# A change to a kernel

A Trainium2 kernel in Tile. Each change is traced through the code before it is run; then its result is given, and at the end why.

## The inputs

From the reference program:

~~~python
D_MODEL = 1024
BATCH = 1
SEQ = 128
DEPTH = 2
DEC_BATCH = 1
DEC_SEQ = 512
PAST_LEN = 128
GRID_W = 64
N_HEADS = 8
N_KV_HEADS = 2
HEAD_DIM = 64
Q_W = N_HEADS * HEAD_DIM
KV_W = N_KV_HEADS * HEAD_DIM
AXIS_DIM = HEAD_DIM // 2
ROPE_THETA = 10000.0
Q_BLOCK = 128
CONV_W = 512
CONV_K = 31
POOL_W = 512
POOL_GROUPS = 4
POOL_GC = POOL_W // POOL_GROUPS
POOL_WINDOWS = (2, 4, 8, 16)
SGU_W = 512
SGU_GROUPS = 4
SGU_GC = SGU_W // SGU_GROUPS
SGU_CHUNK = 128
BRANCH_W = 512
N_BRANCH = 4
D_FF = 4 * D_MODEL
IN_W = Q_W + 2 * KV_W + 2 * CONV_W + POOL_W + 2 * SGU_W
EPS = 1e-6
kernel_name = "hybrid_diffusion_prefix_trunk_step"
_drawn_inputs = setup_inputs
def setup_inputs(seed: int = 0) -> dict:
    key = jax.random.key(seed)
    ks = jax.random.split(key, 32)
    f32 = jnp.float32
    def nrm(k, shape, scale):
        return jax.random.normal(k, shape, f32) * scale
    D = D_MODEL
    return {
        'x_prompt': nrm(ks[0], (BATCH, SEQ, D), 1.0),
        'x_sample': nrm(ks[1], (DEC_BATCH, DEC_SEQ, D), 1.0),
        'cache_k': nrm(ks[2], (DEC_BATCH, DEPTH, PAST_LEN, N_KV_HEADS, HEAD_DIM), 1.0),
        'cache_v': nrm(ks[3], (DEC_BATCH, DEPTH, PAST_LEN, N_KV_HEADS, HEAD_DIM), 1.0),
        'c': nrm(ks[4], (DEC_BATCH, D), 1.0),
        'c_ctx': nrm(ks[5], (D,), 1.0),
        'w_mod': nrm(ks[6], (DEPTH, D, 6 * D), 0.5 * D ** -0.5),
        'b_mod': nrm(ks[7], (DEPTH, 6 * D), 0.01),
        'norm1_g': 1.0 + nrm(ks[8], (DEPTH, D), 0.05),
        'w_in': nrm(ks[9], (DEPTH, D, IN_W), D ** -0.5),
        'q_norm_g': 1.0 + nrm(ks[10], (DEPTH, HEAD_DIM), 0.05),
        'k_norm_g': 1.0 + nrm(ks[11], (DEPTH, HEAD_DIM), 0.05),
        'conv_w': nrm(ks[12], (DEPTH, CONV_K, CONV_W), CONV_K ** -0.5),
        'conv_b': nrm(ks[13], (DEPTH, CONV_W), 0.01),
        'conv_ln_g': 1.0 + nrm(ks[14], (DEPTH, CONV_W), 0.05),
        'conv_ln_b': nrm(ks[15], (DEPTH, CONV_W), 0.01),
        'pool_w': nrm(ks[16], (DEPTH, POOL_GROUPS, POOL_GC, POOL_GC), POOL_GC ** -0.5),
        'pool_scale': 1.0 + nrm(ks[17], (DEPTH, POOL_W), 0.05),
        'sgu_norm_g': 1.0 + nrm(ks[18], (DEPTH, SGU_W), 0.05),
        'sgu_w': nrm(ks[19], (DEPTH, SGU_GROUPS, SGU_CHUNK, SGU_CHUNK), SGU_CHUNK ** -0.5),
        'sgu_b': 1.0 + nrm(ks[20], (DEPTH, SGU_GROUPS, SGU_CHUNK), 0.01),
        'w_branch': nrm(ks[21], (DEPTH, N_BRANCH, BRANCH_W, D), BRANCH_W ** -0.5),
        'w_gate': nrm(ks[22], (DEPTH, D, N_BRANCH * D), D ** -0.5),
        'b_gate': nrm(ks[23], (DEPTH, N_BRANCH * D), 0.01),
        'w_out': nrm(ks[24], (DEPTH, D, D), D ** -0.5),
        'norm2_g': 1.0 + nrm(ks[25], (DEPTH, D), 0.05),
        'w_mlp_in': nrm(ks[26], (DEPTH, D, D_FF), D ** -0.5),
        'w_mlp_out': nrm(ks[27], (DEPTH, D_FF, D), D_FF ** -0.5),
        'final_norm_g': 1.0 + nrm(ks[28], (D,), 0.05),
    }
def setup_inputs(seed=0):
    import zlib
    import numpy as np
    out = dict(_drawn_inputs(seed))
    spreads = {}
    factors = {'cache_k': 8.0,
     'cache_v': 8.0,
     'q_norm_g': 8.0,
     'conv_b': 8.0,
     'conv_ln_g': 7.008,
     'conv_ln_b': 8.0,
     'pool_scale': 5.563,
     'sgu_norm_g': 7.077,
     'sgu_b': 8.0,
     'b_gate': 8.0}
    for name, (base, spread) in spreads.items():
        noise = np.random.default_rng([zlib.crc32(name.encode()), seed]).standard_normal(out[name].shape)
        drawn = base * np.exp(spread * noise) if base else spread * noise
        out[name] = __import__('jax').numpy.asarray(drawn.astype(out[name].dtype))
    for name, factor in factors.items():
        out[name] = (out[name] * factor).astype(out[name].dtype)
    return out
~~~

## The kernel

This version passes the check below.

~~~python
from contextlib import ExitStack, contextmanager
import numpy as np
import concourse.bass as bass
import concourse.tile as tile
from concourse import mybir
from concourse._compat import with_exitstack
F32 = mybir.dt.float32
F32R = mybir.dt.float32r
AF = mybir.ActivationFunctionType
ALU = mybir.AluOpType
AX = mybir.AxisListType
P = 128
D = 1024
KC = D // P
DEPTH = 2
SEQ = 128
LAT = 512
T = SEQ + LAT
TH = T // 2
PAST = 128
NH, NKV, HD = 8, 2, 64
HE = HD // 2
CONV_W, CONV_K = 512, 31
PADC = CONV_K // 2
CB = PADC + SEQ + PADC + LAT + PADC
CO = SEQ + PADC + LAT
NG = 4
WINDOWS = (2, 4, 8, 16)
PP = 8
PB = PP + SEQ + PP + LAT + PP
DFF = 4096
EPS = 1e-6
GRID_W = 64
CONV_LATER = 6000
DMA_AHEAD = 4
FILL = 1.4
TCARGS = dict(schedule_with_timeline_sim=True)
SEGS = ((0, SEQ, 1), (SEQ, T, 0))
HALVES = ((0, TH), (TH, T))
P0 = 512 - TH
BR_ORDER = (0, 3, 2, 1)
def _order():
    r = [("q", i) for i in range(4)] + [("k", 0), ("v", 0)] + [("a", i) for i in range(8)]
    gate = lambda b: [("g", b, m) for m in range(8)]
    branch = lambda b: [("b", b, m) for m in range(4)]
    r += gate(0) + [("sv", i) for i in range(4)] + branch(0) + [("u", i) for i in range(4)]
    r += gate(3) + [("p", i) for i in range(4)] + branch(3)
    r += gate(2) + branch(2) + gate(1) + branch(1)
    r += [("o", m) for m in range(8)] + [("i", 0, j) for j in range(8)]
    for b in range(4):
        if b < 3:
            r += [("i", b + 1, j) for j in range(8)]
        r += [("f", b, m) for m in range(8)]
    return r
ORDER = _order()
NS = len(ORDER)
C_BMOD, C_N1, C_N2, C_BG = 0, 48, 56, 64
C_CW, C_CB, C_LG, C_LB, C_PS = 96, 220, 224, 228, 232
C_QE, C_QO, C_KG, C_KS, C_FG = 236, 237, 238, 239, 240
NC = 248
def _f(x):
    return x.bitcast(F32)
def _run(g):
    try:
        while True:
            next(g)
    except StopIteration as e:
        return e.value
def _weave(main, other, ratio):
    live, due = [main, other], 0.0
    while live:
        due += ratio
        while main in live and (due >= 1 or other not in live):
            due -= 1
            if next(main, StopIteration) is StopIteration:
                live.remove(main)
        if other in live and next(other, StopIteration) is StopIteration:
            live.remove(other)
@with_exitstack
def trunk(ctx, tc, a, o):
    nc = tc.nc
    vec, act, pool, pe, sp = nc.vector, nc.scalar, nc.gpsimd, nc.tensor, nc.sync
    uid = [0]
    def nm(s):
        uid[0] += 1
        return f"{s}{uid[0]}"
    def opened(name):
        return tc.tile_pool(name=name, bufs=1, reuse_waits="tile")
    cst = ctx.enter_context(tc.tile_pool(name="cst", bufs=1))
    wp = ctx.enter_context(tc.tile_pool(name="wp", bufs=1))
    hp = ctx.enter_context(tc.tile_pool(name="hp", bufs=1))
    sm = ctx.enter_context(tc.tile_pool(name="sm", bufs=1))
    ctx.enter_context(tc.manual_schedule(engines={mybir.EngineType.PE, mybir.EngineType.SP}))
    def maker(p, tag, bufs, width):
        def mk(n=width, dt=F32, base=tag):
            return p.tile([P, n], dt, tag=tag, bufs=bufs, padded_shape=[P, width], name=nm(base))
        return mk
    hslot = maker(hp, "h", 16, T)
    gx = maker(hp, "gx", 8, T)
    tmp = maker(hp, "tmp", 6, CB)
    acc = []
    @contextmanager
    def banks(**bufs):
        with tc.tile_pool(name=nm("acc"), bufs=1, space=bass.MemoryType.PSUM, reuse_waits="tile") as p:
            acc.append((p, bufs))
            yield
            acc.pop()
    def psum(tag):
        p, bufs = acc[-1]
        return p.tile([P, 512 if tag in ("pt", "po") else 1024], F32, tag=tag, bufs=bufs[tag], name=nm(tag))
    def small(n, dt=F32, bufs=16):
        return sm.tile([P, n], dt, tag=f"sm{n}", bufs=bufs, name=nm("sm"))
    def const(n, name, dt=F32):
        return cst.tile([P, n], dt, tag=name, name=name)
    @contextmanager
    def later(n):
        save = tc.cur_priority
        tc.cur_priority = save + n
        yield
        tc.cur_priority = save
    ident, ones_d, ones_c, ones_q, ones_k = (const(P, n) for n in ("ident", "ones_d", "ones_c", "ones_q", "ones_k"))
    pfix = const(NG * 32, "pfix")
    epsc = const(4, "epsc")
    cvec = const(2 * KC, "cvec")
    silu = const(KC * 32, "silu")
    modc = [const(96, f"mod{l}") for l in range(DEPTH)]
    lcol = [const(NC, f"cols{l}") for l in range(DEPTH)]
    bgh = const(32, "bgh")
    cw = const(4 * CONV_K, "cw")
    sp.dma_start(out=cvec, in_=a["cvec"])
    x = [gx(base="x") for _ in range(KC)]
    for c in range(KC):
        pool.dma_start(out=x[c], in_=a["x"][c])
    for l in range(DEPTH):
        pool.dma_start(out=lcol[l], in_=a["cols"][l])
    for t, n in ((ident, "ident"), (ones_q, "ones_q"), (ones_k, "ones_k"), (pfix, "pfix")):
        pool.dma_start(out=t, in_=a[n])
    for n, e in enumerate((EPS, HD * EPS)):
        vec.memset(epsc[:, n:n + 1], e)
    eps1, eps_q = (epsc[:, n:n + 1] for n in range(2))
    vec.memset(ones_d, 1.0 / D)
    vec.memset(ones_c, 1.0 / CONV_W)
    vec.memset(silu, 0.0)
    sv3 = silu.rearrange("p (k m) -> p k m", m=32)
    th, t2 = small(2 * KC), small(2 * KC)
    act.activation(th, cvec, AF.Tanh, scale=0.5)
    vec.scalar_tensor_tensor(t2, th, 1.0, cvec, ALU.add, ALU.mult)
    vec.tensor_scalar(sv3[:, :, 0:2], t2.rearrange("p (k s) -> p k s", s=2), 0.5, None, ALU.mult)
    qd = [tc.dram_tile([NH, 4, HE, T], F32, name=f"qd{l}") for l in range(DEPTH)]
    kd = [tc.dram_tile([2, P, T], F32, name=f"kd{l}") for l in range(DEPTH)]
    xd = tc.dram_tile([KC, P, T], F32, name="xd")
    order = [(l, s) for l in range(DEPTH) for s in range(NS)]
    nxt = {"dma": 0, "split": 0, "use": 0}
    raws, ready = {}, {}
    split_on = [vec]
    def raw_tile():
        return wp.tile([P, 1024], F32, tag="raw", bufs=3, name=nm("raw"))
    def split(src, mk, n, eng=None, mkl=None):
        h, lo = mk(n, F32R, "h"), (mkl or mk)(n, F32R, "l")
        act.activation(h, src, AF.Copy)
        (eng or vec).tensor_tensor(lo, src, _f(h), ALU.subtract)
        return h, lo
    wh_, wl_ = maker(wp, "wh", 3, 1024), maker(wp, "wl", 3, 1024)
    def advance(i):
        last = len(order) - 1
        while nxt["dma"] <= min(i + DMA_AHEAD, last):
            l, s = order[nxt["dma"]]
            r = raw_tile()
            sp.dma_start(out=r, in_=a["slabs"][l, s])
            raws[nxt["dma"]] = r
            nxt["dma"] += 1
        while nxt["split"] <= min(i + 2, last):
            n = nxt["split"]
            ready[n] = split(raws.pop(n), wh_, 1024, split_on[0], wl_)
            nxt["split"] += 1
    def use(*key):
        i = nxt["use"]
        assert ORDER[order[i][1]] == key, (key, ORDER[order[i][1]])
        nxt["use"] += 1
        advance(i)
        return tuple(w.rearrange("p (k c) -> p k c", c=P) for w in ready.pop(i))
    def step(v, w, kk, xk, first, last):
        (wh, wl), (xh, xl) = w, xk
        for pi, (w_, x_) in enumerate(((wh, xh), (wh, xl), (wl, xh))):
            for c0, c1 in HALVES:
                pe.matmul(v[:, c0:c1], w_[:, kk, :], x_[:, c0:c1], start=first and pi == 0, stop=last and pi == 2)
    def mtile(w, acts, k0=0):
        v = psum("ps")[:, P0:P0 + T]
        for k, xk in enumerate(acts):
            step(v, w, k0 + k, xk, k == 0, k == len(acts) - 1)
            yield
        return v
    def mtiles(keys, acts):
        vs = [psum(t)[:, P0:P0 + T] for t in ("ps", "ps", "sc")]
        ws = [use(*key) for key in keys]
        for k, xk in enumerate(acts):
            for v, w in zip(vs, ws):
                step(v, w, k, xk, k == 0, k == len(acts) - 1)
            yield
        return vs
    def mm3(dst, w, xk, first, last):
        (wh, wl), (xh, xl) = w, xk
        pe.matmul(dst, wh, xh, start=first, stop=False)
        pe.matmul(dst, wh, xl, start=False, stop=False)
        pe.matmul(dst, wl, xh, start=False, stop=last)
    def rstd_from(v, n, eps_t, eps, mk):
        r, u = mk(n, F32, "r"), mk(n, F32, "u")
        act.activation(r, v, AF.Abs_reciprocal_sqrt, bias=eps_t)
        vec.scalar_tensor_tensor(u, r, -0.5, r, ALU.mult, ALU.mult)
        vec.scalar_tensor_tensor(u, v, eps, u, ALU.add, ALU.mult)
        vec.scalar_tensor_tensor(r, u, 1.5, r, ALU.add, ALU.mult)
        return r
    def colsum(ones, src, n=T):
        hn = (n + 1) // 2
        v = psum("sc")[:, 512 - hn:512 - hn + n]
        for c0, c1 in ((0, hn), (hn, n)):
            pe.matmul(v[:, c0:c1], ones, src[:, c0:c1], start=True, stop=True)
        return v
    def sumsq(acc, xk, n, mk):
        q = mk(n, F32, "sq")
        act.activation(q, xk, AF.Square)
        if acc is None:
            return q
        vec.tensor_tensor(acc, acc, q, ALU.add)
        return acc
    def mod3(l, v):
        return modc[l].rearrange("p (v c s) -> p v c s", v=6, s=2)[:, v]
    def mod_steps(l, g):
        loads = [(k, j) for k in range(KC) for j in range(2)]
        got = {}
        def fetch(n):
            if n < len(loads):
                k, j = loads[n]
                got[n] = raw_tile()
                sp.dma_start(out=got[n], in_=a["w_mod"][l, k * P:(k + 1) * P, (2 * g + j) * D:(2 * g + j + 1) * D])
        fetch(0)
        yield
        t = psum("pt")
        for n, (k, j) in enumerate(loads):
            fetch(n + 1)
            r = got.pop(n)
            for hh in range(2):
                q = 2 * j + hh
                pe.matmul(t[32 * q:32 * q + 32], sv3[:, k, :], r[:, hh * 512:(hh + 1) * 512], start=k == 0, stop=k == KC - 1)
            yield
        rows = tmp(512)
        act.activation(rows, t, AF.Copy)
        yield
        tr = psum("pt")
        for nb in range(4):
            pe.transpose(tr[:, nb * P:(nb + 1) * P], rows[:, nb * P:(nb + 1) * P], ident)
        tv = tr.rearrange("p (n q m) -> p q n m", q=4, m=32)
        bm = lcol[l][:, C_BMOD:C_BMOD + 48].rearrange("p (v c) -> p v c", v=6)
        for q in range(4):
            v, c0 = 2 * g + q // 2, (q % 2) * 4
            vec.tensor_tensor(mod3(l, v)[:, c0:c0 + 4, :], tv[:, q, :, 0:2],
                              bm[:, v, c0:c0 + 4, None].to_broadcast([P, 4, 2]), ALU.add)
        yield
    side = []
    def tick():
        while side:
            if next(side[0], StopIteration) is not StopIteration:
                return
            side.pop(0)
    def flush():
        while side:
            tick()
    def scale_of(l, v, cg):
        s3 = small(2 * KC).rearrange("p (c s) -> p c s", s=2)
        vec.scalar_tensor_tensor(s3, mod3(l, v), 1.0, lcol[l][:, cg:cg + KC, None].to_broadcast([P, KC, 2]), ALU.add, ALU.mult)
        return s3
    def normed(ss, av, bv):
        r = rstd_from(colsum(ones_d, ss), T, eps1, EPS, tmp)
        out = []
        for c in range(KC):
            h0 = tmp(T)
            h, lo = hslot(T, F32R), hslot(T, F32R)
            for c0, c1, s in SEGS:
                vec.scalar_tensor_tensor(h0[:, c0:c1], x[c][:, c0:c1], av[:, c, s:s + 1], r[:, c0:c1], ALU.mult, ALU.mult)
            for c0, c1, s in SEGS:
                act.activation(h[:, c0:c1], h0[:, c0:c1], AF.Identity, bias=bv[:, c, s:s + 1])
            for c0, c1, s in SEGS:
                vec.scalar_tensor_tensor(lo[:, c0:c1], h0[:, c0:c1], bv[:, c, s:s + 1], _f(h)[:, c0:c1], ALU.add, ALU.subtract)
            out.append((h, lo))
        return out
    def qk(l, h, ap):
        lc = lcol[l]
        pt_ = maker(ap, "p", 6, T)
        rC, rS = gx(), gx()
        pool.dma_start(out=rC, in_=a["rope"][0])
        pool.dma_start(out=rS, in_=a["rope"][1])
        pr, sq = {}, {}
        def take_q(i, v):
            grp, e = divmod(i, 2)
            pr[i] = tmp(T)
            act.activation(pr[i], v, AF.Copy, scale=lc[:, (C_QE, C_QO)[e]:(C_QE, C_QO)[e] + 1])
            sq[grp] = sumsq(sq.get(grp), v, T, pt_)
        def rope_q(grp):
            r = rstd_from(colsum(ones_q, sq[grp]), T, eps_q, HD * EPS, pt_)
            cr, sr = gx(), gx()
            vec.tensor_tensor(cr, rC, r, ALU.mult)
            vec.tensor_tensor(sr, rS, r, ALU.mult)
            for e in range(2):
                m1, m2 = gx(), gx()
                vec.tensor_tensor(m1, pr[2 * grp], (cr, sr)[e], ALU.mult)
                vec.tensor_tensor(m2, pr[2 * grp + 1], (sr, cr)[e], ALU.mult)
                vec.tensor_tensor(m1, m1, m2, (ALU.subtract, ALU.add)[e])
                for part, y in enumerate(split(m1, pt_, T)):
                    pool.dma_start(out=qd[l][4 * grp:4 * grp + 4, 2 * part + e], in_=_f(y))
        for i, v in enumerate((yield from mtiles([("q", 0), ("q", 1), ("q", 2)], h))):
            take_q(i, v)
        v = yield from mtile(use("q", 3), h)
        take_q(3, v)
        rope_q(0)
        v = yield from mtile(use("k", 0), h)
        kp, kq = tmp(T), tmp(T)
        ss = sumsq(None, v, T, pt_)
        act.activation(kp, v, AF.Copy)
        rope_q(1)
        v = yield from mtile(use("v", 0), h)
        r = rstd_from(colsum(ones_k, ss), T, eps1, EPS, pt_)
        vec.tensor_tensor(kp, kp, r, ALU.mult)
        for b in range(2):
            pool.dma_start(out=kq[64 * b:64 * b + 64], in_=kp[64 - 64 * b:128 - 64 * b])
        vec.scalar_tensor_tensor(kp, kp, lc[:, C_KG:C_KG + 1], rC, ALU.mult, ALU.mult)
        pool.dma_start(out=o["nk"][l], in_=kp[:, 0:SEQ])
        vec.scalar_tensor_tensor(kq, kq, lc[:, C_KS:C_KS + 1], rS, ALU.mult, ALU.mult)
        vec.tensor_tensor(kp[0:64], kp[0:64], kq[0:64], ALU.subtract)
        vec.tensor_tensor(kp[64:128], kp[64:128], kq[64:128], ALU.add)
        for part, y in enumerate(split(kp, pt_, T)):
            pool.dma_start(out=kd[l][part], in_=_f(y))
        ks = [[ap.tile([P, T + PAST], F32R, tag="kk", bufs=4, name=nm("kk")) for _ in range(2)] for _ in range(NKV)]
        for kv in range(NKV):
            ck = tmp(PAST)
            pool.dma_start(out=ck, in_=a["ck"][l, kv])
            act.activation(ks[kv][0][:, T:], ck, AF.Copy)
            vec.tensor_tensor(ks[kv][1][:, T:], ck, _f(ks[kv][0])[:, T:], ALU.subtract)
            for part in range(2):
                src = kd[l][part].rearrange("(e v i) t -> v e i t", e=2, v=2)[kv]
                for rep in range(2):
                    pool.dma_start(out=_f(ks[kv][part])[64 * rep:64 * rep + 64, 0:T], in_=src)
        vf = tmp(T)
        act.activation(vf, v, AF.Copy)
        pool.dma_start(out=o["nv"][l], in_=vf[:, 0:SEQ])
        vt = ap.tile([P, 6 * 256], F32R, tag="vt", bufs=1, name=nm("vt"))
        v5, f5 = (z.rearrange("p (b v q d) -> p b v q d", b=6, v=2, q=2) for z in (vt, _f(vt)))
        cv = tmp(P)
        pool.dma_start(out=cv, in_=a["cv"][l])
        c3 = cv.rearrange("p (v d) -> p v d", v=2)
        for kv in range(NKV):
            act.activation(v5[:, 5, kv, 0, :], c3[:, kv, :], AF.Copy)
            vec.tensor_tensor(v5[:, 5, kv, 1, :], c3[:, kv, :], f5[:, 5, kv, 0, :], ALU.subtract)
        def v_rows():
            pt = psum("sc")
            for b in range(5):
                pe.transpose(pt[:, b * P:(b + 1) * P], vf[:, b * P:(b + 1) * P], ident)
            pv = pt[:, 0:T].rearrange("p (b v d) -> p b v d", b=5, v=2)
            for kv in range(NKV):
                act.activation(v5[:, 0:5, kv, 0, :], pv[:, :, kv, :], AF.Copy)
                vec.tensor_tensor(v5[:, 0:5, kv, 1, :], pv[:, :, kv, :], f5[:, 0:5, kv, 0, :], ALU.subtract)
        return ks, vt.rearrange("p (b v m) -> p b v m", b=6, v=2), v_rows
    def attention(l, ks, vt, ap, bo):
        pt_ = maker(ap, "p", 6, T)
        hmk, lmk = maker(ap, "pth", 3, 512), maker(ap, "ptl", 3, 512)
        qt_ = maker(ap, "q", 2, T)
        parts = {}
        def scores(hd, q):
            kh, kl = ks[hd // 4]
            out = parts.setdefault(hd, [])
            for qt in range(4):
                v = psum("sc")[:, P0:P0 + T]
                lq = q[:, SEQ + qt * P:SEQ + (qt + 1) * P]
                for pi, kk in enumerate((kh, kl)):
                    for c0, c1 in HALVES:
                        pe.matmul(v[:, c0:c1], lq, kk[:, SEQ + c0:SEQ + c1], start=pi == 0, stop=pi == 1)
                nmax, s_, p_ = small(1), small(1), pt_()
                vec.tensor_reduce(nmax, v, axis=AX.X, op=ALU.max, negate=True)
                act.activation(p_, v, AF.Exp, bias=nmax, accum_out=s_)
                vec.reciprocal(s_, s_)
                vec.tensor_scalar(p_, p_, s_, None, ALU.mult)
                out.append(p_)
                yield
        def values(hd, ps_):
            pp = []
            po = None
            for j in range(6):
                if j < 5:
                    pt = psum("pt")
                    for qt in range(4):
                        pe.transpose(pt[:, qt * P:(qt + 1) * P], ps_[qt][:, j * P:(j + 1) * P], ident)
                    pp.append(split(pt, hmk, 512, None, lmk))
                if j > 0:
                    if po is None:
                        po = psum("po")
                    for pi in range(2):
                        pe.matmul(po, vt[:, j, hd // 4, :], pp[j - 1][pi], start=j == 1 and pi == 0, stop=j == 5 and pi == 1)
                yield
            merge(po, 0, T - SEQ, hd, SEQ)
        def merge(po, b0, n, hd, c0):
            hf = slice(64 * (hd % 2), 64 * (hd % 2) + 64)
            t = tmp(512)
            act.activation(t[0:64, 0:n], po[64:128, b0:b0 + n], AF.Copy)
            s_ = tmp(512)
            vec.tensor_tensor(s_[hf, 0:n], po[0:64, b0:b0 + n], t[0:64, 0:n], ALU.add)
            bh, bl = bo[hd // 2]
            act.activation(bh[hf, c0:c0 + n], s_[hf, 0:n], AF.Copy)
            last[0] = vec.tensor_tensor(bl[hf, c0:c0 + n], s_[hf, 0:n], _f(bh)[hf, c0:c0 + n], ALU.subtract).ins
        def context(kv):
            kh, kl = ks[kv]
            q = qt_(512, F32R)
            pool.dma_start(out=_f(q).rearrange("p (h t) -> p h t", h=4),
                           in_=qd[l][4 * kv:4 * kv + 4].rearrange("h e i t -> (e i) h t")[:, :, 0:SEQ])
            v = psum("sc")[:, 0:512]
            for i in range(4):
                for pi, kk in enumerate((kh, kl)):
                    pe.matmul(v[:, i * P:(i + 1) * P], q[:, i * P:(i + 1) * P], kk[:, 0:SEQ], start=pi == 0, stop=pi == 1)
            yield
            v3 = v.rearrange("p (h t) -> p h t", h=4)
            nmax, s_, p_ = small(4), small(4), pt_(512)
            vec.tensor_reduce(nmax, v3, axis=AX.X, op=ALU.max, negate=True)
            for i in range(4):
                act.activation(p_[:, i * P:(i + 1) * P], v[:, i * P:(i + 1) * P], AF.Exp, bias=nmax[:, i:i + 1], accum_out=s_[:, i:i + 1])
            vec.reciprocal(s_, s_)
            p3 = p_.rearrange("p (h t) -> p h t", h=4)
            vec.tensor_tensor(p3, p3, s_[:, :, None].to_broadcast([P, 4, P]), ALU.mult)
            yield
            yield
            pt = psum("pt")
            for i in range(4):
                pe.transpose(pt[:, i * P:(i + 1) * P], p_[:, i * P:(i + 1) * P], ident)
            pp = split(pt, hmk, 512, None, lmk)
            yield
            yield
            po = psum("po")
            for pi in range(2):
                pe.matmul(po, vt[:, 0, kv, :], pp[pi], start=pi == 0, stop=pi == 1)
            for i in range(4):
                merge(po, i * P, P, 4 * kv + i, 0)
            yield
        def fetch(hd):
            q = qt_(T, F32R)
            pool.dma_start(out=_f(q), in_=qd[l][hd])
            return q
        def steps(g, n):
            for _ in range(n):
                try:
                    next(g)
                except StopIteration as e:
                    return e.value
                yield
        q = fetch(0)
        cur = scores(0, q)
        yield from steps(cur, 4)
        for hd in range(NH):
            done = parts[hd]
            if hd + 1 < NH:
                q = fetch(hd + 1)
                cur = scores(hd + 1, q)
                yield from steps(cur, 2)
            yield from values(hd, done)
            if hd + 1 < NH:
                yield from steps(cur, 2)
        yield from context(0)
        yield from context(1)
    def conv_in(l, c, h, cv):
        g = yield from mtile(use("a", 2 * c), h)
        t = tmp(T)
        act.activation(t, g, AF.Tanh, scale=0.5)
        v = yield from mtile(use("a", 2 * c + 1), h)
        b = cv(CB)
        for p0, p1 in ((0, PADC), (PADC + SEQ, 2 * PADC + SEQ), (CB - PADC, CB)):
            pool.memset(b[:, p0:p1], 0.0)
        for c0, c1, b0 in ((0, SEQ, PADC), (SEQ, T, 2 * PADC + SEQ)):
            vec.scalar_tensor_tensor(b[:, b0:b0 + c1 - c0], t[:, c0:c1], 1.0, v[:, c0:c1], ALU.add, ALU.mult)
        return b
    def conv_taps(l, c, b, cv):
        y = cv(CO)
        vec.tensor_scalar(y, b[:, 0:CO], cw[:, c * CONV_K:c * CONV_K + 1], lcol[l][:, C_CB + c:C_CB + c + 1], ALU.mult, ALU.add)
        for j in range(1, CONV_K):
            vec.scalar_tensor_tensor(y, b[:, j:j + CO], cw[:, c * CONV_K + j:c * CONV_K + j + 1], y, ALU.mult, ALU.add)
        return y
    def conv_out(l, ys, bo, mk):
        lc = lcol[l]
        s = mk(CO)
        vec.tensor_tensor(s, ys[0], ys[1], ALU.add)
        for y in ys[2:]:
            vec.tensor_tensor(s, s, y, ALU.add)
        yield
        m = colsum(ones_c, s, CO)
        ss = None
        for y in ys:
            vec.tensor_tensor(y, y, m, ALU.subtract)
            ss = sumsq(ss, y, CO, mk)
        yield
        r = rstd_from(colsum(ones_c, ss, CO), CO, eps1, EPS, mk)
        hg = small(2 * NG)
        vec.tensor_scalar(hg, lc[:, C_LG:C_LG + 2 * NG], 0.5, None, ALU.mult)
        for c, y in enumerate(ys):
            vec.tensor_tensor(y, y, r, ALU.mult)
            t = mk(CO)
            act.activation(t, y, AF.Tanh, scale=hg[:, c:c + 1], bias=hg[:, NG + c:NG + c + 1])
            vec.tensor_scalar(y, y, hg[:, c:c + 1], hg[:, NG + c:NG + c + 1], ALU.mult, ALU.add)
            z = mk(T)
            for c0, c1, b0 in ((0, SEQ, 0), (SEQ, T, SEQ + PADC)):
                n = c1 - c0
                vec.scalar_tensor_tensor(z[:, c0:c1], t[:, b0:b0 + n], 1.0, y[:, b0:b0 + n], ALU.add, ALU.mult)
            bo.append(split(z, bslot[0], T))
    def gelu2(v, n):
        q, t = tmp(n), tmp(n)
        act.activation(q, v, AF.Square)
        vec.tensor_scalar(q, q, 0.044715, 1.0, ALU.mult, ALU.add)
        vec.tensor_tensor(q, q, v, ALU.mult)
        act.activation(t, q, AF.Tanh, scale=float(np.sqrt(2.0 / np.pi)))
        vec.scalar_tensor_tensor(q, t, 1.0, v, ALU.add, ALU.mult)
        return q
    def sgu_v(l, h, mk):
        ac = [psum(t) for t in ("sc", "pt", "po", "ps")]
        dst = [ac[0][:, 0:512], ac[0][:, 512:1024], ac[1], ac[2], ac[3][:, 0:512]]
        gr, sb, wr = mk(512), mk(512), mk(512)
        for t, n in ((gr, "sgu_g"), (wr, "sgu_w"), (sb, "sgu_b")):
            pool.dma_start(out=t, in_=a[n][l])
        sw = split(wr, mk, 512)
        for s in range(4):
            wh, wl = (w.rearrange("p k c -> p (k c)") for w in use("sv", s))
            for b in range(5):
                for kk in range(2):
                    k = 2 * s + kk
                    hh, hl = (z[:, b * P:(b + 1) * P] for z in h[k])
                    ws = slice(kk * 512, (kk + 1) * 512)
                    for pi, (x_, w_) in enumerate(((hh, wh), (hh, wl), (hl, wh))):
                        pe.matmul(dst[b], x_, w_[:, ws], start=k == 0 and pi == 0, stop=k == KC - 1 and pi == 2)
                yield
        vs, s_ = [], small(5)
        for b in range(5):
            q = gelu2(dst[b], 512)
            g, t = mk(512), tmp(512)
            vec.tensor_copy(g, q)
            act.activation(t, q, AF.Square, accum_out=s_[:, b:b + 1])
            vs.append(g)
        vec.tensor_scalar(s_, s_, 1.0 / CONV_W, 4 * EPS, ALU.mult, ALU.add)
        r, u = small(5), small(5)
        act.activation(r, s_, AF.Abs_reciprocal_sqrt)
        vec.scalar_tensor_tensor(u, r, -0.5, r, ALU.mult, ALU.mult)
        vec.tensor_tensor(u, u, s_, ALU.mult)
        vec.scalar_tensor_tensor(r, u, 1.5, r, ALU.add, ALU.mult)
        vn = []
        for b in range(5):
            vec.scalar_tensor_tensor(vs[b], vs[b], r[:, b:b + 1], gr, ALU.mult, ALU.mult)
            vn.append(split(vs[b], mk, 512))
        return vn, sw, sb
    def sgu_out(g, vn, sw, sb, h):
        v = yield from mtile(use("u", g), h)
        us = gelu2(v, T)
        t = psum("sc")
        cs = slice(g * P, (g + 1) * P)
        for b in range(5):
            mm3(t[:, b * P:(b + 1) * P], tuple(z[:, cs] for z in vn[b]), tuple(z[:, cs] for z in sw), True, True)
        y = tmp(T)
        y3, t3 = (z.rearrange("p (b i) -> p b i", i=P) for z in (y, t[:, 0:T]))
        vec.tensor_tensor(y3, t3, sb[:, None, cs].to_broadcast([P, 5, P]), ALU.add)
        vec.scalar_tensor_tensor(y, y, 0.5, us, ALU.mult, ALU.mult)
        return split(y, bslot[0], T)
    def pool_in(g, h, mk):
        v = yield from mtile(use("p", g), h)
        b = tmp(PB)
        for p0, p1 in ((0, PP), (PP + SEQ, 2 * PP + SEQ), (PB - PP, PB)):
            pool.memset(b[:, p0:p1], 0.0)
        parts = ((0, SEQ, PP), (SEQ, T, 2 * PP + SEQ))
        for c0, c1, b0 in parts:
            act.activation(b[:, b0:b0 + c1 - c0], v[:, c0:c1], AF.Copy)
        w = WINDOWS[g]
        cur, n, st = b, PB, 1
        bufs = [tmp(PB), tmp(PB)]
        while st < w:
            n -= st
            nx = bufs[0]
            pool.tensor_tensor(nx[:, 0:n], cur[:, 0:n], cur[:, st:st + n], ALU.add)
            cur, st = nx, 2 * st
            bufs.reverse()
        off = PP - w // 2
        fx = pfix[:, g * 32:(g + 1) * 32]
        for f0, b0 in ((0, 0), (8, SEQ - 8), (16, SEQ + PP), (24, SEQ + PP + LAT - 8)):
            pool.tensor_tensor(cur[:, off + b0:off + b0 + 8], cur[:, off + b0:off + b0 + 8], fx[:, f0:f0 + 8], ALU.mult)
        z = tmp(T)
        for c0, c1, b0 in parts:
            o0 = b0 - PP + off
            vec.scalar_tensor_tensor(z[:, c0:c1], cur[:, o0:o0 + c1 - c0], 1.0 / w, b[:, b0:b0 + c1 - c0], ALU.mult, ALU.subtract)
        return split(z, mk, T)
    def pool_out(l, zs, pw):
        out = []
        for g in range(NG):
            v = yield from mtile([w.rearrange("p (g d) -> p g d", g=NG) for w in pw], [zs[g]], k0=g)
            h, lo = bslot[0](T, F32R), bslot[0](T, F32R)
            sc = lcol[l][:, C_PS + g:C_PS + g + 1]
            act.activation(h, v, AF.Copy, scale=sc)
            vec.scalar_tensor_tensor(lo, v, sc, _f(h), ALU.mult, ALU.subtract)
            out.append((h, lo))
        return out
    def gate(bi, m, h, gs):
        v = yield from mtile(use("g", bi, m), h)
        g = gx()
        act.activation(g, v, AF.Tanh, scale=0.5, bias=bgh[:, bi * 8 + m:bi * 8 + m + 1])
        gs.append(g)
    def branch(bi, gs, br, merged, mg):
        for mp in range(4):
            w = use("b", bi, mp)
            for m in (2 * mp, 2 * mp + 1):
                v = yield from mtile(w, br, k0=4 * (m % 2))
                if merged[m] is None:
                    merged[m] = mg()
                    vec.scalar_tensor_tensor(merged[m], gs[m], 1.0, v, ALU.add, ALU.mult)
                else:
                    vec.scalar_tensor_tensor(gs[m], gs[m], 1.0, v, ALU.add, ALU.mult)
                    pool.tensor_tensor(merged[m], merged[m], gs[m], ALU.add)
                tick()
    def gates(bi, h):
        gs = []
        for m in range(KC):
            _run(gate(bi, m, h, gs))
            tick()
        return gs
    def residual(xc, v, gv, c):
        for c0, c1, s in SEGS:
            vec.scalar_tensor_tensor(xc[:, c0:c1], v[:, c0:c1], gv[:, c, s:s + 1], xc[:, c0:c1], ALU.mult, ALU.add)
    bslot, last = [None], [None]
    ss = None
    for c in range(KC):
        ss = sumsq(ss, x[c], T, tmp)
    main = ExitStack()
    main.enter_context(banks(ps=2, sc=1, pt=1, po=1))
    side.append(mod_steps(0, 0))
    flush()
    for l in range(DEPTH):
        lc = lcol[l]
        h = normed(ss, scale_of(l, 1, C_N1), mod3(l, 0))
        vec.tensor_scalar(bgh, lc[:, C_BG:C_BG + 32], 0.5, None, ALU.mult)
        vec.tensor_scalar(cw, lc[:, C_CW:C_CW + 4 * CONV_K], 0.5, None, ALU.mult)
        split_on[0] = pool
        with opened(f"mx{l}") as mx:
            bslot[0] = maker(mx, "bo", 8, T)
            cv = maker(mx, "cv", 5, CB)
            merged, gs, ys = [None] * KC, [], []
            with opened(f"at{l}") as ap:
                ks, vt, v_rows = _run(qk(l, h, ap))
                for c in range(2):
                    ys.append(_run(conv_in(l, c, h, cv)))
                v_rows()
                at = [(bslot[0](T, F32R), bslot[0](T, F32R)) for _ in range(4)]
                def fill():
                    for c in range(2, 4):
                        ys.append((yield from conv_in(l, c, h, cv)))
                    for m in range(KC):
                        yield from gate(0, m, h, gs)
                main.close()
                with banks(ps=1, sc=1, pt=3, po=1):
                    _weave(fill(), attention(l, ks, vt, ap, at), FILL)
                main.enter_context(banks(ps=2, sc=1, pt=1, po=1))
            with later(CONV_LATER), tc.issue_after(last[0]):
                ys = [conv_taps(l, c, b, cv) for c, b in enumerate(ys)]
            with opened(f"mg{l}") as mgp:
                mg = maker(mgp, "mg", 8, T)
                with opened(f"sg{l}") as gp:
                    mk = maker(gp, "v", 15, 512)
                    vn, sw, sb = _run(sgu_v(l, h, mk))
                    _run(branch(0, gs, at, merged, mg))
                    sg = [_run(sgu_out(g, vn, sw, sb, h)) for g in range(NG)]
                side.extend([mod_steps(l, 1), mod_steps(l, 2)])
                gs = gates(3, h)
                with opened(f"pl{l}") as gp:
                    mk = maker(gp, "z", 8, T)
                    zs = [_run(pool_in(g, h, mk)) for g in range(NG)]
                    wmk = maker(gp, "pw", 3, 512)
                    wr = wmk(512)
                    pool.dma_start(out=wr, in_=a["pool_w"][l])
                    pw = split(wr, wmk, 512)
                    _run(branch(3, gs, sg, merged, mg))
                    gs = gates(2, h)
                    po = _run(pool_out(l, zs, pw))
                    _run(branch(2, gs, po, merged, mg))
                with opened(f"co{l}") as gp:
                    co = []
                    steps = conv_out(l, ys, co, maker(gp, "c", 8, CO))
                    next(steps)
                    gs = []
                    for m in range(KC):
                        _run(gate(1, m, h, gs))
                        tick()
                        if m in (0, 2):
                            next(steps, None)
                    _run(branch(1, gs, co, merged, mg))
                flush()
                g1 = small(2 * KC).rearrange("p (c s) -> p c s", s=2)
                vec.tensor_scalar(g1, mod3(l, 2), 0.5, None, ALU.mult)
                x = [gx(base="x") for _ in range(KC)]
                for c in range(KC):
                    pool.dma_start(out=x[c], in_=(a["x"] if l == 0 else xd)[c])
                mh = [split(m, hslot, T) for m in merged]
        split_on[0] = vec
        ss = None
        for m in range(KC):
            residual(x[m], _run(mtile(use("o", m), mh)), g1, m)
            ss = sumsq(ss, x[m], T, tmp)
        h = normed(ss, scale_of(l, 4, C_N2), mod3(l, 3))
        with opened(f"ml{l}") as mp:
            fslot = maker(mp, "f", 32, T)
            def relu2(v):
                r = tmp(T)
                act.activation(r, v, AF.Relu)
                vec.tensor_tensor(r, r, r, ALU.mult)
                return split(r, fslot, T)
            def mlp_in(b):
                out = []
                if b == 0:
                    out += [relu2(v) for v in _run(mtiles([("i", 0, j) for j in range(3)], h))]
                for j in range(len(out), 8):
                    out.append(relu2(_run(mtile(use("i", b, j), h))))
                return out
            f = mlp_in(0)
            if l + 1 < DEPTH:
                side.append(mod_steps(l + 1, 0))
            ss = None
            for b in range(4):
                fn = mlp_in(b + 1) if b < 3 else None
                for m in range(KC):
                    residual(x[m], _run(mtile(use("f", b, m), f)), mod3(l, 5), m)
                    tick()
                    if b == 3:
                        ss = sumsq(ss, x[m], T, tmp)
                        if l + 1 < DEPTH:
                            pool.dma_start(out=xd[m], in_=x[m])
                f = fn
        flush()
    r = rstd_from(colsum(ones_d, ss), T, eps1, EPS, tmp)
    main.close()
    for c in range(KC):
        y = tmp(T)
        vec.scalar_tensor_tensor(y, x[c], lcol[0][:, C_FG + c:C_FG + c + 1], r, ALU.mult, ALU.mult)
        sp.dma_start(out=o["y"][c], in_=y)
def _kslab(w):
    k = w.shape[0] // P
    return w.reshape(k, P, w.shape[1]).transpose(1, 0, 2).reshape(P, -1)
def _slab(key, w):
    kind, i2 = key[0], 2 * np.arange(HE)
    o1 = NH * HD
    o2 = o1 + P
    o3 = o2 + P
    o4 = o3 + 2 * CONV_W
    o5 = o4 + 512
    if kind == "g":
        c = key[1] * D + key[2] * P
        return _kslab(w["w_gate"][:, c:c + P])
    if kind == "b":
        return np.concatenate([_kslab(w["w_branch"][key[1]][:, m * P:(m + 1) * P]) for m in (2 * key[2], 2 * key[2] + 1)], axis=1)
    if kind == "o":
        return _kslab(w["w_out"][:, key[1] * P:(key[1] + 1) * P])
    if kind == "i":
        c = key[1] * 1024 + key[2] * P
        return _kslab(w["w_mlp_in"][:, c:c + P])
    if kind == "f":
        return _kslab(w["w_mlp_out"][key[1] * 1024:(key[1] + 1) * 1024, key[2] * P:(key[2] + 1) * P])
    n = key[1]
    if kind == "sv":
        return _kslab(w["w_in"][2 * n * P:(2 * n + 2) * P, o5 + 512:o5 + 1024])
    cols = {
        "q": lambda: np.concatenate([h * HD + i2 + n % 2 for h in range(4 * (n // 2), 4 * (n // 2) + 4)]),
        "k": lambda: np.concatenate([o1 + kv * HD + i2 + e for e in range(2) for kv in range(2)]),
        "v": lambda: np.arange(o2, o3),
        "a": lambda: o3 + (CONV_W if n % 2 == 0 else 0) + (n // 2) * P + np.arange(P),
        "p": lambda: o4 + n * P + np.arange(P),
        "u": lambda: o5 + n * P + np.arange(P),
    }[kind]()
    return _kslab(w["w_in"][:, cols])
def _slabs(w):
    return np.stack([_slab(k, w) for k in ORDER])
def _col(v):
    return np.asarray(v).reshape(-1, P).T
def _cols(l, i):
    t = np.zeros((P, NC), np.float32)
    t[:, C_BMOD:C_BMOD + 48] = _col(i["b_mod"][l])
    t[:, C_N1:C_N1 + 8] = _col(i["norm1_g"][l])
    t[:, C_N2:C_N2 + 8] = _col(i["norm2_g"][l])
    t[:, C_BG:C_BG + 32] = _col(i["b_gate"][l])
    t[:, C_CW:C_CW + 124] = i["conv_w"][l].reshape(CONV_K, 4, P).transpose(2, 1, 0).reshape(P, -1)
    t[:, C_CB:C_CB + 4] = _col(i["conv_b"][l])
    t[:, C_LG:C_LG + 4] = _col(i["conv_ln_g"][l])
    t[:, C_LB:C_LB + 4] = _col(i["conv_ln_b"][l])
    t[:, C_PS:C_PS + 4] = _col(i["pool_scale"][l])
    qg, kg = i["q_norm_g"][l], i["k_norm_g"][l]
    t[:, C_QE] = np.tile(qg[0::2], 4)
    t[:, C_QO] = np.tile(qg[1::2], 4)
    t[:, C_KG] = np.concatenate([kg[0::2]] * 2 + [kg[1::2]] * 2)
    t[:, C_KS] = np.concatenate([kg[1::2]] * 2 + [kg[0::2]] * 2)
    t[:, C_FG:C_FG + 8] = _col(i["final_norm_g"])
    return t
def _shape_constants():
    n = np.arange(LAT)
    inv = np.float32(10000.0) ** (-np.arange(0, HE, 2, dtype=np.float32) / np.float32(HE))
    ang = np.concatenate([(n // GRID_W).astype(np.float32)[:, None] * inv,
                          (n % GRID_W).astype(np.float32)[:, None] * inv], axis=1)
    rope = np.zeros((2, P, T), np.float32)
    rope[0, :, :SEQ] = 1.0
    rope[0, :, SEQ:] = np.tile(np.cos(ang).T, (4, 1))
    rope[1, :, SEQ:] = np.tile(np.sin(ang).T, (4, 1))
    fix = np.ones((P, NG, 32), np.float32)
    for g, w in enumerate(WINDOWS):
        for f0, n_, t0 in ((0, SEQ, 0), (8, SEQ, SEQ - 8), (16, LAT, 0), (24, LAT, LAT - 8)):
            t = np.arange(t0, t0 + 8)
            cnt = np.clip(t - w // 2 + w, 0, n_) - np.clip(t - w // 2, 0, n_)
            fix[:, g, f0:f0 + 8] = (w / cnt).astype(np.float32)
    p = np.arange(P)
    oq = (p[:, None] // 32 == p[None] // 32).astype(np.float32)
    ok = ((p[:, None] // 32) % 2 == (p[None] // 32) % 2).astype(np.float32) / HD
    return {"rope": rope, "pfix": fix.reshape(P, -1), "ones_q": oq, "ones_k": ok, "ident": np.eye(P, dtype=np.float32)}
def _arrays(i):
    x = np.concatenate([i["x_prompt"][0].T, i["x_sample"][0].T], axis=1)
    r = {"x": x.reshape(KC, P, T)}
    r["cvec"] = np.stack([_col(i["c"][0]), _col(i["c_ctx"])], axis=2).reshape(P, -1)
    r["w_mod"] = i["w_mod"]
    ws = ("w_in", "w_gate", "w_branch", "w_out", "w_mlp_in", "w_mlp_out")
    r["slabs"] = np.stack([_slabs({k: i[k][l] for k in ws}) for l in range(DEPTH)])
    r["cols"] = np.stack([_cols(l, i) for l in range(DEPTH)])
    ck = i["cache_k"][0].transpose(0, 2, 3, 1).reshape(DEPTH, NKV, HE, 2, PAST).transpose(0, 1, 3, 2, 4)
    r["ck"] = np.concatenate([ck, ck], axis=2).reshape(DEPTH, NKV, P, PAST)
    r["cv"] = i["cache_v"][0].reshape(DEPTH, PAST, P)
    r["sgu_g"] = np.repeat(i["sgu_norm_g"][:, None, :], P, axis=1)
    r["sgu_w"] = i["sgu_w"].transpose(0, 3, 1, 2).reshape(DEPTH, P, 512)
    r["sgu_b"] = np.repeat(i["sgu_b"].reshape(DEPTH, 1, 512), P, axis=1)
    r["pool_w"] = i["pool_w"].transpose(0, 2, 1, 3).reshape(DEPTH, P, 512)
    r.update(_shape_constants())
    return {k: np.ascontiguousarray(v) for k, v in r.items()}
_OUTS = {"y": (KC, P, T), "nk": (DEPTH, P, SEQ), "nv": (DEPTH, P, SEQ)}
def kernel(**inputs):
    import concourse.bacc as _bacc
    from concourse.bass_utils import run_bass_kernel_spmd as _run
    arrays = {f"in_{k}": v for k, v in _arrays({k: np.asarray(v) for k, v in inputs.items()}).items()}
    nc = _bacc.Bacc("TRN2", target_bir_lowering=False, num_devices=1)
    a = {k[3:]: nc.dram_tensor(k, v.shape, mybir.dt.from_np(v.dtype), kind="ExternalInput").ap() for k, v in arrays.items()}
    o = {k: nc.dram_tensor(f"out_{k}", s, F32, kind="ExternalOutput").ap() for k, s in _OUTS.items()}
    with tile.TileContext(nc, **TCARGS) as tc:
        trunk(tc, a, o)
    r = _run(nc, [arrays], core_ids=[0]).results[0]
    y = r["out_y"].reshape(D, T).T
    nk = r["out_nk"].reshape(DEPTH, 2, NKV, HE, SEQ).transpose(0, 4, 2, 3, 1).reshape(1, DEPTH, SEQ, NKV, HD)
    nv = r["out_nv"].reshape(DEPTH, NKV, HD, SEQ).transpose(0, 3, 1, 2)[None]
    return y[None, :SEQ], y[None, SEQ:], nk, nv
~~~

## The check

Each version is built for the chip and then run in the instruction-level simulator with its race detector on. The run must end, and the outputs must be finite and agree with the reference within bounds. A version can fail by a data race, a semaphore race, a deadlock, NaN or inf, wrong values, a read of memory that it has not written, or a refusal by the build. The simulator fills memory that was never written with NaN and refuses most reads of bytes that still belong to an earlier tile. Tile gives a tile its slot at its first write; tiles of one tag take their slots in the order in which the code first writes them, while other ready work may be reordered; a deadlock over slots is found when the kernel is built.

## Change 1, to the kernel above

~~~diff
--- before.py
+++ after.py
@@ -33,7 +33,7 @@
 GRID_W = 64
 CONV_LATER = 6000
 DMA_AHEAD = 4
-FILL = 1.4
+FILL = 0.7
 TCARGS = dict(schedule_with_timeline_sim=True)
 SEGS = ((0, SEQ, 1), (SEQ, T, 0))
 HALVES = ((0, TH), (TH, T))
@@ -108,7 +108,8 @@
     def psum(tag):
         p, bufs = acc[-1]
         return p.tile([P, 512 if tag in ("pt", "po") else 1024], F32, tag=tag, bufs=bufs[tag], name=nm(tag))
-    def small(n, dt=F32, bufs=16):
+    def small(n, dt=F32):
+        bufs = 16 if n == 1 else 6
         return sm.tile([P, n], dt, tag=f"sm{n}", bufs=bufs, name=nm("sm"))
     def const(n, name, dt=F32):
         return cst.tile([P, n], dt, tag=name, name=name)
@@ -285,7 +286,7 @@
         return out
     def qk(l, h, ap):
         lc = lcol[l]
-        pt_ = maker(ap, "p", 6, T)
+        pt_ = maker(ap, "p", 8, T)
         rC, rS = gx(), gx()
         pool.dma_start(out=rC, in_=a["rope"][0])
         pool.dma_start(out=rS, in_=a["rope"][1])
@@ -360,42 +361,35 @@
                 vec.tensor_tensor(v5[:, 0:5, kv, 1, :], pv[:, :, kv, :], f5[:, 0:5, kv, 0, :], ALU.subtract)
         return ks, vt.rearrange("p (b v m) -> p b v m", b=6, v=2), v_rows
     def attention(l, ks, vt, ap, bo):
-        pt_ = maker(ap, "p", 6, T)
-        hmk, lmk = maker(ap, "pth", 3, 512), maker(ap, "ptl", 3, 512)
-        qt_ = maker(ap, "q", 2, T)
-        parts = {}
-        def scores(hd, q):
-            kh, kl = ks[hd // 4]
-            out = parts.setdefault(hd, [])
+        pt_ = maker(ap, "p", 8, T)
+        hmk, lmk = maker(ap, "pth", 2, 512), maker(ap, "ptl", 2, 512)
+        qt_ = maker(ap, "q", 3, 512)
+        parts, halves = {}, {}
+        def scores(hd, qt, q):
+            v = psum("sc")[:, P0:P0 + T]
+            lq = q[:, qt * P:(qt + 1) * P]
+            for pi, kk in enumerate(ks[hd // 4]):
+                for c0, c1 in HALVES:
+                    pe.matmul(v[:, c0:c1], lq, kk[:, SEQ + c0:SEQ + c1], start=pi == 0, stop=pi == 1)
+            nmax, s_, p_ = small(1), small(1), pt_()
+            vec.tensor_reduce(nmax, v, axis=AX.X, op=ALU.max, negate=True)
+            act.activation(p_, v, AF.Exp, bias=nmax, accum_out=s_)
+            vec.reciprocal(s_, s_)
+            vec.tensor_scalar(p_, p_, s_, None, ALU.mult)
+            parts[hd, qt] = p_
+        def turn(hd, j):
+            pt = psum("pt")
             for qt in range(4):
-                v = psum("sc")[:, P0:P0 + T]
-                lq = q[:, SEQ + qt * P:SEQ + (qt + 1) * P]
-                for pi, kk in enumerate((kh, kl)):
-                    for c0, c1 in HALVES:
-                        pe.matmul(v[:, c0:c1], lq, kk[:, SEQ + c0:SEQ + c1], start=pi == 0, stop=pi == 1)
-                nmax, s_, p_ = small(1), small(1), pt_()
-                vec.tensor_reduce(nmax, v, axis=AX.X, op=ALU.max, negate=True)
-                act.activation(p_, v, AF.Exp, bias=nmax, accum_out=s_)
-                vec.reciprocal(s_, s_)
-                vec.tensor_scalar(p_, p_, s_, None, ALU.mult)
-                out.append(p_)
-                yield
-        def values(hd, ps_):
-            pp = []
-            po = None
-            for j in range(6):
-                if j < 5:
-                    pt = psum("pt")
-                    for qt in range(4):
-                        pe.transpose(pt[:, qt * P:(qt + 1) * P], ps_[qt][:, j * P:(j + 1) * P], ident)
-                    pp.append(split(pt, hmk, 512, None, lmk))
-                if j > 0:
-                    if po is None:
-                        po = psum("po")
-                    for pi in range(2):
-                        pe.matmul(po, vt[:, j, hd // 4, :], pp[j - 1][pi], start=j == 1 and pi == 0, stop=j == 5 and pi == 1)
-                yield
-            merge(po, 0, T - SEQ, hd, SEQ)
+                pe.transpose(pt[:, qt * P:(qt + 1) * P], parts[hd, qt][:, j * P:(j + 1) * P], ident)
+            halves[hd, j] = split(pt, hmk, 512, None, lmk)
+        def values(hd, j):
+            if j == 0:
+                parts["po"] = psum("po")
+            po = parts["po"]
+            for pi in range(2):
+                pe.matmul(po, vt[:, 1 + j, hd // 4, :], halves[hd, j][pi], start=j == 0 and pi == 0, stop=j == 4 and pi == 1)
+            if j == 4:
+                merge(po, 0, T - SEQ, hd, SEQ)
         def merge(po, b0, n, hd, c0):
             hf = slice(64 * (hd % 2), 64 * (hd % 2) + 64)
             t = tmp(512)
@@ -416,7 +410,7 @@
                     pe.matmul(v[:, i * P:(i + 1) * P], q[:, i * P:(i + 1) * P], kk[:, 0:SEQ], start=pi == 0, stop=pi == 1)
             yield
             v3 = v.rearrange("p (h t) -> p h t", h=4)
-            nmax, s_, p_ = small(4), small(4), pt_(512)
+            nmax, s_, p_ = small(4), small(4), tmp(512)
             vec.tensor_reduce(nmax, v3, axis=AX.X, op=ALU.max, negate=True)
             for i in range(4):
                 act.activation(p_[:, i * P:(i + 1) * P], v[:, i * P:(i + 1) * P], AF.Exp, bias=nmax[:, i:i + 1], accum_out=s_[:, i:i + 1])
@@ -438,30 +432,29 @@
                 merge(po, i * P, P, 4 * kv + i, 0)
             yield
         def fetch(hd):
-            q = qt_(T, F32R)
-            pool.dma_start(out=_f(q), in_=qd[l][hd])
+            q = qt_(512, F32R)
+            pool.dma_start(out=_f(q), in_=qd[l].rearrange("h e i t -> h (e i) t")[hd, :, SEQ:T])
             return q
-        def steps(g, n):
-            for _ in range(n):
-                try:
-                    next(g)
-                except StopIteration as e:
-                    return e.value
+        side_units = {4: context(0), 6: context(1)}
+        q = fetch(0)
+        for hd in range(NH + 1):
+            nq = fetch(hd + 1) if hd + 1 < NH else None
+            for u in ("S0", "T0", "S1", "T1", "V0", "S2", "T2", "V1", "S3", "T3", "V2", "T4", "V3", "V4"):
+                i = int(u[1])
+                if u[0] == "S" and hd < NH:
+                    scores(hd, i, q)
+                elif u[0] == "T" and hd:
+                    turn(hd - 1, i)
+                elif u[0] == "V" and hd:
+                    values(hd - 1, i)
+                else:
+                    continue
                 yield
-        q = fetch(0)
-        cur = scores(0, q)
-        yield from steps(cur, 4)
-        for hd in range(NH):
-            done = parts[hd]
-            if hd + 1 < NH:
-                q = fetch(hd + 1)
-                cur = scores(hd + 1, q)
-                yield from steps(cur, 2)
-            yield from values(hd, done)
-            if hd + 1 < NH:
-                yield from steps(cur, 2)
-        yield from context(0)
-        yield from context(1)
+                if hd in side_units and i % 2 == 0:
+                    if next(side_units[hd], StopIteration) is StopIteration:
+                        del side_units[hd]
+                    yield
+            q = nq
     def conv_in(l, c, h, cv):
         g = yield from mtile(use("a", 2 * c), h)
         t = tmp(T)
~~~

### Trace

1. The hunks, in order.
   - `FILL` goes from 1.4 to 0.7. This is only the weave ratio.
   - `small` keeps 16 slots for `sm1` and gives 6 to `sm16`, `sm8`, `sm5`, `sm4`.
   - Tag `p` goes from 6 to 8 slots, in `qk` and in `attention`.
   - `attention`: `pth`/`ptl` go from 3 to 2 slots, and `q` from 2 slots of 640 columns to 3 of 512. `scores`, `turn`, `values` become single units, with results in `parts` and `halves`.
   - `context` takes its `p_` from `tmp(512)`.
   - `fetch` loads only latent columns. A unit list replaces `steps`, and `context(0)`/`context(1)` are stepped inside heads 4 and 6 through `side_units`.

2. `FILL`. In `_weave`, `due += 0.7` gives fewer steps of `fill()` per step of attention. Both generators still drain, because `live` is emptied in either case. `use` asserts slab order, and only `fill` calls `use` here, so that order is unchanged.

3. `small`. `sm16` holds `th`, `t2`, then one `s3` or `g1` at a time. `sm8` holds `hg`, `sm5` holds `s_`, `r`, `u`, and `sm4` holds two tiles per context. At most 4 are live in any of these, so 6 slots suffice.

4. Space while `at` is open, rounded to 32 bytes per tile.
   - Constants 7584, `wp` 36864, `h` 40960, `gx` 20480, `tmp` 6 x 2752 = 16512.
   - `sm`: 512 + 384 + 3 x 192 = 1472.
   - `bo` 20480, `cv` 5 x 2752 = 13760.
   - `ap`: `p` 8 x 2560 = 20480, `kk` 4 x 3072 = 12288, `vt` 6144, `pth`+`ptl` 8192, `q` 6144; together 53248.
   - The sum is 211360 bytes. The Trainium skill's SBUF page leaves about 208 KiB per partition, so about 1,500 bytes remain. The later `mg`+`sg` phase has 20480 + 30720 = 51200 in place of 53248.

5. `fetch`. `qd[l]` is `[8, 4, 32, 640]`. `"h e i t -> h (e i) t"` merges adjacent dims into 128 rows, and `[hd, :, SEQ:T]` is 128 x 512, which fits `qt_(512, F32R)`. `lq = q[:, qt*P:(qt+1)*P]` drops the old SEQ offset consistently, so query 0 is still column 128 of `qd`. The context's `q` shares tag and width. Live `q` tiles in head 4 are the current one, the next and the context's, which is three slots. Head 6 is the same.

6. Do the 8 `p` slots hold? `S0` to `S3` of head h fill four while `T0` to `T4` read the four of head h-1. `T4` is the last reader of `parts[h-1, *]`. `S0` of head h+1 comes after it in PE order and takes a slot that `T4` has released. At most 8 are live.

7. `pth`/`ptl` with two slots, plain head: T0 takes A, T1 takes B, V0 frees A, T2 takes A, V1 frees B, T3 takes B, V2 frees A, T4 takes A, V3 and V4 follow. Every slot is freed by an earlier PE instruction.
   The epilogue pass hd = 8 skips the S units, since `hd < NH` is false, and still runs T and V for head 7. In hd = 0 only S units run. `parts[hd-1, qt]` and `halves[hd-1, j]` are therefore always set before they are read.

8. The index fed to the vt block: `vt[:, 1 + j, ...]` for j = 0..4 covers blocks 1 to 5. The start flag is at j == 0 and the stop flag at j == 4, matching the old 1..5. The transposes take columns j*128 of the 640-wide `p_`, and scores start at `kk[:, SEQ + c0]`. Values agree.

9. Context stepping in head 4. The condition is `if hd in side_units and i % 2 == 0`, tested after each unit that ran. The even units are S0, T0, V0, S2, T2, V2, T4, V4. The generator's yields give:
   - next 1, after S0: q and scores into `sc`;
   - next 2, after T0: softmax;
   - next 3, after V0: nothing (the second of two yields);
   - next 4, after S2: transposes into `pt` and split into `pth`/`ptl`;
   - next 5, after T2: nothing;
   - next 6, after V2: `po = psum("po")`, two matmuls, four merges;
   - next 7, after T4: StopIteration.

10. Does next 4 starve `pth`? T0 is in A, T1 in B, V0 frees A, and the context takes A. T2's transposes need only `pt`, which has three slots, so PE passes on to V1, and that frees B for T2's split. T3's transposes go to `pt`, V2 reads B and frees it, and T3's split takes B. A is held until the context's value matmuls at next 6. This order works as long as next 6 itself can run.

11. `sc` has one slot. The context scores at next 1 come after S0, whose readers (reduce and exp) do not depend on later PE work. S1 then waits for the context's softmax, which reads `sc` on VectorE and ScalarE. That needs nothing later on PE either.

12. Can next 6 get its bank? The pool is opened by `with banks(ps=1, sc=1, pt=3, po=1)`, unchanged: 2 + 2 + 3 + 1 = 8 banks, and `po` has one slot. In head 4, unit V0 runs `parts["po"] = psum("po")` and writes it with `start=j == 0`. That tile belongs to head 3. V1, V2, V3 and V4 all accumulate into it, and `if j == 4: merge(...)` holds its last reads, so the slot is released only after V4.

13. The PE order around that point is V0, ..., V1, S3, T3, V2, context `pe.matmul(po, vt[:, 0, kv, :], pp[pi], ...)`, T4, V3, V4. The context's first write to its own `po` is its matmul, so that is where it takes its slot. The only `po` slot belongs to head 3's tile. Its release needs the `merge` after V4, and V4 sits later on PE.

14. Could the builder let V3 and V4 pass the context matmul? `tc.manual_schedule(engines={mybir.EngineType.PE, mybir.EngineType.SP})` names PE as an engine whose order the code fixes. The skill's TensorE page also says that only LDWEIGHTS are pulled ahead while matmuls keep program order. The matmul therefore waits for a release that depends on instructions queued behind it. In the old code the contexts ran after the last `values`, whose `merge` had already been issued, so this overlap of two `po` tiles is new.

15. Head 6 repeats this with `context(1)` and head 5's accumulator. It is never reached. `tmp(512)` for the context's softmax is one of 6 `tmp` slots, released at next 4, and no hold on it depends on PE work behind next 4.

16. Weighing: space, values and indices close. The single-slot `po` cycle does not depend on the weave ratio, since the order within attention is fixed, and it arises in layer 0. Two live `po` tiles with one slot and a fixed PE order leave no schedule that proceeds. The forecast is a deadlock over slots, found when the kernel is built.

Verdict before the run: it deadlocks (chance of passing: 4 in 100).

### Result

The version deadlocked.

~~~text
DeadlockException: Deadlock detected!
Tile h400_2015 (needed by I-2017, InstActivation from kernel.py::161) is waiting for a slot of tag 'wh' of pool 'wp' (bufs=3); all of that tag's slots are held by h298_1559, h331_1711, h362_1852.
Tile raw427_2147 (needed by I-2148, InstDMACopy from kernel.py::170) is waiting for a slot of tag 'raw' of pool 'wp' (bufs=3); all of that tag's slots are held by raw330_1709, raw361_1850, raw399_2013.
Tile q436_2180 (needed by I-2181, InstDMACopy from kernel.py::405) is waiting for a slot of tag 'q' of pool 'at0' (bufs=3); all of that tag's slots are held by q324_1689, q386_1970, q431_2160.
Tile po372_1906 (needed by I-1907, InstMatmult from kernel.py::430) is waiting for a slot of tag 'po' of pool 'acc181' (bufs=1); all of that tag's slots are held by po349_1797.
If the tiles on a line above must be live at the same time, raise bufs= for their tag or give some of them another tag.
  line 832, in kernel: with tile.TileContext(nc, **TCARGS) as tc:
~~~

## Trying a fix

Steps 12 to 14 found it: po372_1906, first written by the context's `InstMatmult`, waits for the only `po` slot, held by po349_1797, head 4's own accumulator rather than head 3's. The other three waits follow. The context's result needs another PSUM slot without exceeding eight banks.

~~~diff
--- before.py
+++ after.py
@@ -426,5 +426,5 @@
             yield
             yield
-            po = psum("po")
+            po = psum("pt")
             for pi in range(2):
                 pe.matmul(po, vt[:, 0, kv, :], pp[pi], start=pi == 0, stop=pi == 1)
~~~

The context matmul now needs a `pt` slot. Tag order in head 4 is T0, T1, context transposes, T2, T3, context values, T4. The context transposes' slot is freed by a split that needs only V0, which is earlier on PE, and T4 follows T2's split, which needs V1. Both `pth` slots close likewise. Banks stay at eight and SBUF space is unchanged at 211360 bytes. A `tmp` shortage or a hidden fault in head 6 is the remaining risk. Chance of passing: 87 in 100.

The patched version passed the check.

The pass confirms that the context's result fits among the three `pt` slots in both layers; the patched version was not run on a chip. The patch cures the fault and keeps the interleaving; the context values now share `pt` with the transposes. The same line serves `context(1)` in head 6. One statement in the try is false: "head 4's own accumulator rather than head 3's". The unit is `values(hd - 1, i)`, so in pass 4 the tile is head 3's.

## Why change 1 failed

The rule comes from the message and the code: a second tile of a one-slot tag cannot be first written on a fixed-order engine ahead of the matmuls whose results the first tile's release needs. Before the change, the contexts ran after the last `values`, so each earlier `merge` had been issued before a context first wrote its `po`.

On a chip. The build stops while the instructions are being ordered, so no program exists and nothing reaches a chip.

The trace in hindsight. The forecast was right. Steps 12 and 13 decided it: the single `po` slot, then the order V2, context matmul, T4, V3, V4. The count in step 9 recounts to the sixth advance after V2. The bytes in step 4 recount to 211360, with about 1,500 left. The `pth` trace in step 10 also holds, and the patched version keeps that order and passes.

Step 14 rests partly on the name `manual_schedule` for the fixed PE order; the reported wait, with head 3's tile holding the slot, bears it out. Step 16's claim that the weave ratio plays no part follows from the code; other ratios were not run. Step 15's second cycle in head 6 was not reached, and the patched version lacks it, since `context(1)` runs the same changed line.

To carry over. When a generator is interleaved into another sequence on an engine with fixed order, and its tiles share a tag with tiles of that sequence that can hold every slot, count its yields to the exact unit where its first write falls. Check that one slot's earlier tile can be released by then: none of its uses, on any engine, may be or depend on an instruction that the fixed-order engine runs after that write.
